# A change to a kernel

A Trainium2 kernel in raw Bass. Each change is traced through the code before it is run; then its result is given, and at the end why.

## The inputs

From the reference program:

~~~python
D_MODEL = 1024
BATCH = 1
SEQ = 256
DEPTH = 2
N_HEADS = 16
HEAD_DIM = D_MODEL // N_HEADS
N_KV_GROUPS = 4
HEADS_PER_GROUP = N_HEADS // N_KV_GROUPS
N_BRANCH = 3
CMP_LEN = 32
CMP_STRIDE = 16
CMP_HIDDEN = 4 * HEAD_DIM
SLC_LEN = 64
SLC_TOP_N = 16
WINDOW = 512
Q_BLOCK = 64
D_FF = 2816
CONV_WIDTH = 3
RMS_EPS = 1e-6
NEG_INF = -1e30
FORCE_SCORE = 1e30
GRID_W = 64
CTX_LEN = 256
N_MIXERS = 3
Q_BLOCK_2 = 128
ROPE_BASE = 10000.0
NORM_EPS = 1e-6
DIFF_DH = 64
DIFF_HEADS = D_MODEL // (2 * DIFF_DH)
GQA_DH = 128
GQA_HEADS = D_MODEL // GQA_DH
GQA_KV_HEADS = max(GQA_HEADS // 4, 1)
GQA_GROUP = GQA_HEADS // GQA_KV_HEADS
GLA_HEADS = 4
GLA_DK = D_MODEL // 2
GLA_DV = D_MODEL
GLA_DK_H = GLA_DK // GLA_HEADS
GLA_DV_H = GLA_DV // GLA_HEADS
GLA_GATE_RANK = 16
GLA_TAU = 16.0
GLA_CHUNK = 64
FFN_HIDDEN = ((8 * D_MODEL // 3 + 255) // 256) * 256
N_A = len(range(0, DEPTH, N_MIXERS))
N_B = len(range(1, DEPTH, N_MIXERS))
N_C = len(range(2, DEPTH, N_MIXERS))
def setup_inputs(seed=0):
    out = dict(first_inputs(seed))
    for name, value in second_inputs(seed + 1).items():
        if name != "x":
            out[name + "_2"] = value
    return out
def setup_inputs(seed=0):
    import zlib
    import numpy as np
    out = dict(_drawn_inputs(seed))
    spreads = {}
    factors = {'ada_b': 2.814,
     'kv_norm_g': 3.07,
     'kv_ada_b': 8.0,
     'cmp_pos': 3.199,
     'ada_b_2': 5.0,
     'norm1_g_2': 8.0,
     'norm2_g_2': 8.0,
     'diff_q_norm_2': 8.0,
     'diff_k_norm_2': 8.0,
     'diff_lambda_q1_2': 64.0,
     'diff_lambda_k1_2': 64.0,
     'diff_lambda_q2_2': 8.0,
     'diff_lambda_k2_2': 8.0,
     'diff_subln_2': 8.0,
     'gqa_q_norm_2': 8.0,
     'gqa_k_norm_2': 8.0}
    for name, (base, spread) in spreads.items():
        noise = np.random.default_rng([zlib.crc32(name.encode()), seed]).standard_normal(out[name].shape)
        drawn = base * np.exp(spread * noise) if base else spread * noise
        out[name] = jnp.asarray(drawn.astype(out[name].dtype))
    for name, factor in factors.items():
        out[name] = (out[name] * factor).astype(out[name].dtype)
    return out
~~~

## The kernel

This version passes the check below. Parts that the changes do not touch are left out, as marked.

~~~python
from contextlib import ExitStack, contextmanager
import concourse.bass as bass
import numpy as np
from concourse import mybir
F32 = mybir.dt.float32
F32R = mybir.dt.float32r
ALU = mybir.AluOpType
ACT = mybir.ActivationFunctionType
AX_X = mybir.AxisListType.X
P = 128
D = 1024
KC = D // P
# ... lines 13 to 15 left out
UNIT = 2048
WCOL = UNIT // KC
RING = 3
ADA_RING = 2
EPS = 1e-6
DH = 64
HEADS = 16
GROUPS = 4
# ... lines 24 to 32 left out
VEC_UNITS = 4
# ... lines 34 to 41 left out
    def done(self, ins, sem, label=None, by=1):
        ins.then_inc(sem, by)
        self.now[sem.name] = self.now.get(sem.name, 0) + by
        if label is not None:
            assert label not in self.marks, label
            self.marks[label] = self.now[sem.name]
    def at(self, label):
        return 1 if self.known is None else self.known[label]
def trace(nc, t, io, out, stop):
    ctx = ExitStack()
    with ctx:
        def sb(name, shape, dt=F32):
            return ctx.enter_context(nc.sbuf_tensor(name, shape, dt))
        def sem(name):
            return ctx.enter_context(nc.semaphore(name))
# ... lines 57 to 61 left out
        h_hi = sb("h_hi", [P, KC * 512], F32R)
# ... lines 63 to 67 left out
        ident = sb("ident", [P, P])
        ones = sb("ones", [P, P])
        cols = sb("cols", [P, 512])
        modv = sb("modv", [P, 32, 16])
        modc = sb("modc", [P, 3, 16])
        ada_row = sb("ada_row", [P, 512])
# ... lines 74 to 78 left out
        astat = sb("astat", [P, 2, 8, 4])
        bank_all = ctx.enter_context(nc.psum_tensor("bank", [P, 8, 512], F32))
        bank = [bank_all[:, i, :] for i in range(8)]
# ... lines 82 to 87 left out
        w_used = sem("w_used")
# ... lines 89 to 98 left out
        mid_done = sem("mid_done")
        mhi_done = sem("mhi_done")
# ... lines 101 to 107 left out
        pe_s = sem("pe_s")
        dve_s = sem("dve_s")
        act_s = sem("act_s")
        pool_s = sem("pool_s")
# ... lines 112 to 136 left out
        def rv(v):
            return v if v < CMP_AT else v + 1
# ... lines 139 to 142 left out
        def ring_free(n):
            m = n // VEC_UNITS
            v = m if m < CMP_AT else m - 1
            if m != CMP_AT and v in made_by_dve(m + 1):
                return acc_s, 8 * len(made_by_dve(m)) + 2 * (n % VEC_UNITS) + 2
            return ada_used, n + 1 - VEC_UNITS * len(made_by_dve(m))
# ... lines 149 to 155 left out
        def mv(s, j):
            return VECS.index(s["v0"] + j)
# ... lines 158 to 178 left out
        N = dict(unit=0, vec=2, chunk=0, bstep=0, silu=0, step=[0, 0, 0])
        def add(kind, w_in, w_out, T, nvec, v0, g_pre, g_post, weight, steps, parts, bsteps, Td=None):
# ... lines 181 to 195 left out
        half, one = 0.5, 1.0
# ... lines 197 to 245 left out
        for J in range(len(nsa_jobs) + 3):
# ... lines 247 to 265 left out
        class Wide:
# ... lines 267 to 283 left out
            def tiles(w, n):
                return 2 if not w.diff and n < 4 else 4
            def out_bank(w, n, half):
                return bank[2 * (n % 2) + half if w.diff else ((4,), (6,), (7,), (6,), (7, 1), (2, 3))[n][half]]
            def nat(w, n):
                return mid[:, 8192 + n % 2 * D:8192 + n % 2 * D + w.tiles(n) * WCOL]
            def dest(w, n, c):
                return w.qT[:, 2 * n + c, :] if n < 4 else w.kT[:, 2 * (n - 4) + c, :]
# ... lines 292 to 295 left out
        diff_jobs = [(h, tt, 0 if tt < 2 else 2) for h in range(8) for tt in range(4)]
# ... lines 297 to 302 stand in the diff
            return flat_astat[:, J % 4 * 8 + 2:J % 4 * 8 + 3]
        def d_inv(J):
            return flat_astat[:, J % 4 * 8 + 3:J % 4 * 8 + 4]
        def d_den(J, m_):
            return ada_row[:, 128 + 2 * J + m_:129 + 2 * J + m_]
        aT_d = [mid[:, 10240 + b * 512:10240 + (b + 1) * 512] for b in range(2)]
        probs_g = [mid[:, 6144 + b * 512:6144 + (b + 1) * 512] for b in range(2)]
# ... lines 310 to 332 left out
        def h32(s, k, tt):
# ... lines 334 to 345 left out
        def h32_pair(k):
            return mid[:, 6 * D + k * 256:6 * D + (k + 1) * 256].rearrange("p (t c) -> p t c", t=2)
        def xt(s, tt, k):
            return bank[(s["xb"] + 2 * tt + k // 4) % 8][:, k % 4 * P:(k % 4 + 1) * P]
        def xt_pair(c, k):
            z = (4 + 4 * c + k // 4) % 8
            return bank_all[:, z:z + 3:2, k % 4 * P:(k % 4 + 1) * P]
        def h_at(buf, s, k, tt, n=1):
# ... lines 354 to 371 left out
        def pairs_late(s):
            return s["kind"] == "gqa"
# ... lines 374 to 378 left out
        at = [KEEP]
# ... lines 380 to 384 left out
        kT = keep(2, GROUPS, 256).rearrange("p (b g t) -> p b g t", b=2, g=GROUPS)
# ... lines 386 to 407 left out
        qT = mid[:, 2048:4096].rearrange("p (c t) -> p c t", c=KC)
# ... lines 409 to 620 left out
                t.done(g.tensor_tensor(dst, h32_pair(k), hi, ALU.subtract), pool_s, (tag, "lo", k, c))
# ... lines 622 to 640 left out
        def _(act):
            a = nc.scalar
            def split(n, i=None, per=0):
# ... lines 644 to 648 left out
                if n >= RING or i is not None:
                    act.wait_ge(w_used, n - RING + 1 + k)
                a.copy(w_hi[:, s, :], stage[:, s, :]).then_inc(hi_done, 1)
            def mid_split(s, j, i=None, first=False):
                T = s["Td"]
                o = s["slots"]
                slot = j % RING
# ... lines 656 to 662 stand in the diff
                if s["kind"] == "diff" and j == 0:
                    act.wait_ge(act_s, t.at((f"s{s['n']}", "evo", 1)))
                elif s["kind"] == "nsa":
                    act.wait_ge(act_s, t.at((f"s{s['n']}", "o", 2 * j + 1)))
                elif s["kind"] == "gqa" and j == 0:
                    act.wait_ge(act_s, t.at((f"s{s['n']}", "evO", 1)))
                elif s["kind"] not in ("ffn", "conv"):
                    act.wait_ge(act_s, t.at((f"s{s['n']}", "o")))
                elif i is None:
                    act.wait_ge(mid_done, s["c"] + (2 * j + 2 if j < RING else 2 * s["bsteps"]))
                a.copy(h_hi[:, o + slot * 2 * T:o + (slot + 1) * 2 * T], mid[:, bass.ds(c, 2 * T)]).then_inc(mhi_done, 1)
# ... lines 674 to 713 left out
            def affine(s, k):
                tag = f"s{s['n']}"
                act.wait_ge(pe_s, t.at((tag, "tr", 0, k // 4)))
                t.done(a.activation(h32(s, k, 0), xt(s, 0, k), ACT.Identity, scale=modc[:, s["A"], k:k + 1],
                                    bias=modv[:, mv(s, 0), k:k + 1]), act_s, (tag, "h32", k, 0))
            def hi(s, k0, n, tt):
                tag = f"s{s['n']}"
                act.wait_ge(act_s if on_act(s, k0, tt) else dve_s, t.at((tag, "h32", k0 + n - 1, tt)))
# ... lines 722 to 728 stand in the diff
                for tt in (2, 3):
# ... lines 730 to 739 stand in the diff
                    for tt in range(n_prev):
                        y_stats(prev, tt)
# ... lines 742 to 744 left out
                if second_pairs(s):
# ... lines 746 to 751 left out
                    x_norm(prev, s, 2, [lambda k=k: hi_pair(s, k, s["cs"][0]) for k in s["ks"][3:5]])
                    for k in s["ks"][5:]:
                        hi_pair(s, k, s["cs"][0])
# ... lines 755 to 761 stand in the diff
                else:
# ... lines 763 to 765 left out
                    act.wait_ge(dve_s, t.at((tag, "A", 0)))
# ... lines 767 to 804 left out
            def gate(s, tag, c):
                for h in range(2):
                    act.wait_ge(pe_s, t.at((tag, "gate", c, h)))
                    t.done(a.copy(gate_b[:, c, h * 512:(h + 1) * 512], gate_bank(s, h, c)[:, :]), act_s, (tag, "gateb", c, h))
# ... lines 809 to 838 left out
            def nsa_act(s, tag):
                u = s["u"]
                act.wait_ge(dve_s, t.at("q_scale"))
                for n in range(4):
                    split(u + n + AHEAD)
                    for q in range(2):
                        act.wait_ge(*unit_part(s, tag, n, q))
                        t.done(a.activation(qT[:, 2 * n + q, :], bank[2 * (n % 2) + q][:, 0:256], ACT.Copy,
                                            scale=q_scale[:, 2 * n + q:2 * n + q + 1]), act_s, (tag, "ev", n, q))
# ... lines 848 to 851 left out
                for J in range(len(jobs) + 5):
# ... lines 853 to 858 left out
                    if J < len(jobs):
# ... lines 860 to 864 left out
                        else:
                            for r in range(R):
                                ins = a.activation(pr[:, r, 0:nk], pr[:, r, 0:nk], ACT.Exp, scale=-1.0,
                                                   bias=n_stat(J, 0)[:, r:r + 1], accum_out=n_stat(J, 1)[:, r:r + 1])
                        t.done(ins, act_s, (tag, "exp", J))
                    if 0 <= J - 3 < len(jobs):
# ... lines 871 to 875 left out
                        act.wait_ge(pe_s, t.at((tag, "slot", n)))
                        t.done(a.copy(pT[i % 2][0:w, 0, :], bank[4 + n % 2][0:w, :]), act_s, (tag, "evac", n))
                    if J == 12:
# ... lines 879 to 884 stand in the diff
                for n in range(s["units"] + 1):
                    if n < s["units"]:
# ... lines 887 to 893 stand in the diff
                                if 2 <= n:
                                    act.wait_ge(pe_s, t.at((tag, "ut", n - 2)))
                                dst = w.nat(n)[:, half * 512:(half + 1) * 512]
# ... lines 897 to 900 left out
                            t.done(a.copy(dst, b), act_s, (tag, "ev", n, half))
                        if n < w.nk:
                            if n:
# ... lines 904 to 947 stand in the diff
                        h = jobs[J - 4][0]
                        act.wait_ge(pe_s, t.at((tag, "pv", J - 4)))
                        t.done(a.copy(w.qT[:, h, :], bank[6 + h % 2][:, :]), act_s, (tag, "evO", h))
                        act.wait_ge(act_s, t.at((tag, "evO", h)))
# ... lines 952 to 976 stand in the diff
                        t.done(a.copy(pT_g[i % 2], bank[2 + i % 2][:, :]), act_s, (tag, "evT", i))
# ... lines 978 to 991 left out
            for si, s in enumerate(subs):
# ... lines 993 to 1032 left out
                if s["kind"] in ("ffn", "conv"):
                    for k in range(s["Td"] // 256):
                        gate(s, tag, k)
                    if T == 512:
                        mid_split(s, 0)
                def turn_over(j, i):
                    if i is not None or j + 1 < s["bsteps"]:
# ... lines 1040 to 1046 stand in the diff
                    if j == s["bsteps"] - 1 and i is None and early_half(nxt):
                        act.wait_ge(w_used, s["u"] + s["units"] + j - 1)
                        hi_pair(nxt, nxt["ks"][5], nxt["cs"][0])
# ... lines 1050 to 1054 left out
        def _(dve):
# ... lines 1056 to 1062 left out
            def mid_split(s, j, i=None):
                T = s["Td"]
                o = s["slots"]
                slot = j % RING
                c = 2 * j * T if i is None else i * (2 * RING * T) + 2 * j * T
                r = slice(o + slot * 2 * T, o + (slot + 1) * 2 * T)
                dve.wait_ge(mhi_done, s["b"] + j + 1 + (0 if i is None else i * RING))
                v.tensor_tensor(h_lo[:, r], mid[:, bass.ds(c, 2 * T)], h_hi[:, r].bitcast(F32), ALU.subtract).then_inc(mlo_done, 1)
# ... lines 1071 to 1127 left out
                    t.done(v.scalar_tensor_tensor(out=modc[:, s["A"], 8 * st:8 * st + 8], in0=modv[:, mv(s, 1), 8 * st:8 * st + 8],
                                                  scalar=1.0, in1=g, op0=ALU.add, op1=ALU.mult), dve_s, (tag, "A", st))
# ... lines 1130 to 1193 left out
                t.done(v.tensor_scalar(h32(s, k, tt), xt(s, tt, k), modc[:, s["A"], k:k + 1], modv[:, mv(s, 0), k:k + 1], ALU.mult, ALU.add),
                       dve_s, (tag, "h32", k, tt))
# ... lines 1196 to 1201 left out
                t.done(v.tensor_scalar(h32_pair(k), xt_pair(c, k), modc[:, s["A"], 8 * c + k:8 * c + k + 1],
                                       modv[:, mv(s, 0), 8 * c + k:8 * c + k + 1], ALU.mult, ALU.add), dve_s, (tag, "h32", k, c))
# ... lines 1204 to 1208 left out
                t.done(v.tensor_tensor(dst, h32_pair(k), hi, ALU.subtract), dve_s, (tag, "lo", k, c))
# ... lines 1210 to 1215 left out
            def late_pairs(s):
                for k in s["ks"]:
                    affine_pair(s, k, s["cs"][1])
# ... lines 1219 to 1271 left out
            def gate(s, tag, st):
                if st == 0:
                    dve.wait_ge(ada_col, rv(mv(s, 2)) + 1)
                gv = modv[:, mv(s, 2), 8 * st:8 * st + 8]
                if s["post"]:
                    t.done(v.scalar_tensor_tensor(out=modc[:, 2, 8 * st:8 * st + 8], in0=gv, scalar=s["weight"],
                                                  in1=cols[:, s["g_post"]:s["g_post"] + 8], op0=ALU.mult, op1=ALU.mult), dve_s, (tag, "G", st))
# ... lines 1279 to 1343 left out
                            t.done(v.tensor_tensor(pr[:, :, 0:nk], pr[:, :, 0:nk], least, ALU.subtract), dve_s, (tag, "bias", J))
# ... lines 1345 to 1374 left out
            def wide_dve(s, tag):
# ... lines 1376 to 1390 left out
                neg = flat_diag[:, 256:256 + 2 * dh].rearrange("p (x a q) -> p x a q", a=2, q=q4)[:, :, 0]
# ... lines 1392 to 1407 left out
                    t.done(ins, dve_s, (tag, "tables", k))
# ... lines 1409 to 1416 stand in the diff
                        nat = w.nat(n)
# ... lines 1418 to 1438 left out
                        t.done(v.tensor_tensor(x, t1, t2, ALU.add), dve_s, (tag, "rope", n))
# ... lines 1440 to 1445 left out
            def diff_dve(s, tag, w):
                jobs = diff_jobs
                def osum(h):
                    dve.wait_ge(act_s, t.at((tag, "osq", h)))
                    t.done(v.reduce_sum(ada_row[:, 4 * h:4 * h + 4], silu_t[:, h % 2, :].rearrange("p (t d) -> p t d", t=4), AX_X), dve_s, (tag, "osum", h))
                for J in range(len(jobs) + 1):
                    if J < len(jobs):
                        h, tt, k0 = jobs[J]
                        b, nk = J % 2, (4 - k0) * P
# ... lines 1455 to 1461 stand in the diff
                        i = J - 1
                        nk = (4 - jobs[i][2]) * P
                        p0, p1 = probs_d[(i + 2) % 4][0][:, 0:nk], probs_d[(i + 2) % 4][1][:, 0:nk]
                        dve.wait_ge(act_s, t.at((tag, "exp", i)))
                        t.done(v.reciprocal(d_inv(i), d_den(i, 1)), dve_s, (tag, "inv", i))
                        dve.wait_ge(dve_s, t.at((tag, "inv", i)))
                        t.done(v.scalar_tensor_tensor(out=d_coef(i), in0=d_inv(i), scalar=NEG_LAM, in1=d_den(i, 0), op0=ALU.mult, op1=ALU.mult), dve_s, (tag, "coef", i))
                        dve.wait_ge(dve_s, t.at((tag, "coef", i)))
                        t.done(v.scalar_tensor_tensor(out=p0, in0=p1, scalar=d_coef(i), in1=p0, op0=ALU.mult, op1=ALU.add), dve_s, (tag, "p", i))
# ... lines 1471 to 1486 stand in the diff
            def gqa_dve(s, tag, w):
                jobs = gqa_jobs
                for J in range(len(jobs) + 1):
# ... lines 1490 to 1494 left out
                        t.done(v.tensor_scalar(astat[:, b, 1, 0:1], astat[:, b, 0, 0:1], -1.0, None, ALU.mult), dve_s, (tag, "neg", J))
                    if 0 <= J - 1:
                        i = J - 1
                        b = i % 2
                        dve.wait_ge(act_s, t.at((tag, "exp", i)))
# ... lines 1500 to 1514 left out
            for si, s in enumerate(subs):
# ... lines 1516 to 1525 left out
                if s["kind"] == "ffn":
                    def step(j, i=None):
                        split(u + 2 * j + 2, i, 6)
                        split(u + 2 * j + 3, i, 6)
                        if j == 10 and T == 512:
# ... lines 1531 to 1536 stand in the diff
                            else:
                                dve.wait_ge(w_used, u + 2 * j + 2 + k)
                            o = (2 * j + q) * T if i is None else i * (6 * T) + (2 * j + q) * T
                            v.tensor_tensor(mid[:, bass.ds(o, T)], silu_t[:, q, 0:T], bank[up_bank(s, j, i) + 2 + q][:, 0:T], ALU.mult).then_inc(mid_done, 1)
# ... lines 1541 to 1567 left out
                elif s["kind"] == "conv":
                    w0 = col_at["a_conv"]
                    for j in range(4):
# ... lines 1571 to 1577 left out
                        for q in range(2):
# ... lines 1579 to 1603 left out
                            else:
                                dve.wait_ge(w_used, u + 3 * j + 3)
                            v.tensor_tensor(mid[:, k * T:(k + 1) * T], y1, bank[6 + q][:, 0:256], ALU.mult).then_inc(mid_done, 1)
# ... lines 1607 to 1613 left out
                    continue
                elif s["kind"] == "nsa":
# ... lines 1616 to 1622 stand in the diff
                        mid_split(s, j + 1, i)
                    if i is not None or j + AHEAD < s["bsteps"]:
# ... lines 1625 to 1643 left out
        def _(pe):
# ... lines 1645 to 1663 left out
            def vec_sum(vi, i=None, z=5, o=0):
                k = 0 if i is None else i
                if vi or i is not None:
                    pe.wait_ge(ada_col, rv(vi) + k)
                pe.wait_ge(ada_rowed, rowed(rv(vi)) + k)
# ... lines 1669 to 1671 left out
            def acc_sum(vi, z, i=None):
                pe.wait_ge(acc_s, acc_base(vi) + (8 if i is None else i * 8))
                pe.wait_ge(ada_col, rv(vi) + (0 if i is None else i - 1))
                for st in range(streams(vi)):
                    for c in range(KC):
                        if is_late(vi):
                            o = 32 * st + 4 * c
                            ins = m.matmul(bank[z][:, o:o + 4], acc[st][:, c * P:(c + 1) * P], ones[:, 0:4], start=True, stop=True)
# ... lines 1680 to 1686 stand in the diff
                        if k < KC:
                            pe.wait_ge(act_s, t.at((f"s{s['n']}", "hi", group_of(s, k, 1), 1)))
                            h0 = s["hb"] + k * T
                            wh = w_hi[:, slot, k * WCOL + q * P:k * WCOL + (q + 1) * P]
                            wl = w_lo[:, slot, k * WCOL + q * P:k * WCOL + (q + 1) * P]
                            m.matmul(dst[:, 0:T], wh, h_hi[:, h0:h0 + T], start=(k == 0), stop=False)
                            m.matmul(dst[:, 0:T], wl, h_hi[:, h0:h0 + T], start=False, stop=False)
                        if k:
                            if lo_second(s, k - 1, 0):
                                pe.wait_ge(dve_s, t.at((f"s{s['n']}", "lo", 4, 0)))
                            pe.wait_ge(pool_s, t.at(lo_mark(s, k - 1)))
                            h0 = s["hb"] + (k - 1) * T
                            wh = w_hi[:, slot, (k - 1) * WCOL + q * P:(k - 1) * WCOL + (q + 1) * P]
                            ins = m.matmul(dst[:, 0:T], wh, h_lo[:, h0:h0 + T], start=False, stop=(k == KC))
                    return ins
                for k in ks:
                    if first:
                        pe.wait_ge(pool_s, t.at(lo_mark(s, k)))
                    h0 = s["hb"] + k * T
                    wh = w_hi[:, slot, k * WCOL + q * P:k * WCOL + (q + 1) * P]
                    wl = w_lo[:, slot, k * WCOL + q * P:k * WCOL + (q + 1) * P]
# ... lines 1708 to 1713 stand in the diff
                lo_s = pool_s if c == s["cs"][0] else dve_s
                if first:
                    pe.wait_ge(dve_s, t.at((tag, "h32", ks[3], c)))
# ... lines 1717 to 1735 left out
            def first_step_pairs(s):
                u = s["u"]
                for c in s["cs"]:
                    for part in range(2):
# ... lines 1740 to 1743 left out
                        for q in range(2):
                            first = part == 0 and q == 0
# ... lines 1746 to 1756 left out
            def gate(s, tag, c):
                if s["post"]:
                    gv = modc[:, 2, 8 * c:8 * c + 8]
                    pe.wait_ge(dve_s, t.at((tag, "G", c)))
                else:
                    gv = modv[:, mv(s, 2), 8 * c:8 * c + 8]
                    pe.wait_ge(ada_col, max(rv(mv(s, 2)), rv(s["v"] + 2) if s["dv"] else 0) + 1)
                for h in range(2):
                    if c:
                        pe.wait_ge(act_s, t.at((tag, "gateb", c - 1, h)))
                    for k in range(4):
                        ins = m.transpose(gate_bank(s, h, c)[:, k * P:(k + 1) * P], gv[:, 4 * h + k:4 * h + k + 1].broadcast_to([P, P]), ident[:, :])
                    t.done(ins, pe_s, (tag, "gate", c, h))
            def down(s, tag, after, after_s):
                T = s["Td"]
                n_tiles = T // P
                nb = s["bsteps"]
                o = s["slots"]
                u = s["u"] + s["units"]
# ... lines 1776 to 1783 stand in the diff
                    pe.wait_ge(mlo_done, s["b"] + j + 1 + k)
                def products(j, i, tt, kcs=(0, 1), halves=((0, 1),)):
                    slot, ms = (u + j) % RING, j % RING
                    for hs in halves:
                        for kc in kcs:
                            first = i is None and j == 0 and kc == 0
                            last = j == nb - 1 and kc == 1 and i is None
# ... lines 1791 to 1800 left out
                def step(j, i):
                    ready(j, i)
# ... lines 1803 to 1808 stand in the diff
                            pe.wait_ge(act_s, t.at((tag, "o", 2 * GROUPS - 1)))
                        ins = products(j, i, tt)
                    ins.then_inc(w_used, 1)
# ... lines 1812 to 1818 left out
                if s["dv"]:
                    for j in range(2, nb - 2):
                        step(j, None)
                        if j == 2 and s["nvec"] == 5:
                            pe.wait_ge(mid_done, s["c"] + 2 * nb)
# ... lines 1824 to 1829 left out
                for tt in range(n_tiles):
                    for j in range(nb - 2, nb):
                        if tt == 0:
                            ready(j)
                        last = tt == n_tiles - 1 and j == nb - 1
# ... lines 1835 to 1925 left out
            def nsa_pe(s, tag):
# ... lines 1927 to 1952 left out
                for J in range(len(jobs) + 4):
# ... lines 1954 to 1987 left out
                    if 0 <= J - 4 < len(jobs):
# ... lines 1989 to 2003 left out
                                               tile_position=(0, 64 * e))
# ... lines 2005 to 2010 stand in the diff
                        ins = rows_product(s, tag, w.out_bank(n, 1)[:, tt % 2 * WCOL:(tt % 2 + 1) * WCOL], (u + n) % RING, tt, WCOL, n == 0 and tt == 2)
# ... lines 2012 to 2016 left out
                for n in range(s["units"] + 1):
                    if n < s["units"]:
# ... lines 2019 to 2026 stand in the diff
                                pe.wait_ge(act_s, t.at((tag, "ev", n - 2, half)))
                            ins = rows_product(s, tag, w.out_bank(n, half)[:, tt % 2 * WCOL:(tt % 2 + 1) * WCOL],
                                               (u + n) % RING, tt, WCOL, n == 0 and tt % 2 == 0)
                            if tt == order[-1]:
                                ins.then_inc(w_used, 1)
                            elif tt % 2:
                                t.done(ins, pe_s, (tag, "pu", n))
# ... lines 2034 to 2068 stand in the diff
                        src, dst = (probs_d[(i + 2) % 4][0], bank[4 + i % 2]) if w.diff else (probs_g[i % 2], bank[2 + i % 2])
                        pe.wait_ge(dve_s, t.at((tag, "p", i)))
# ... lines 2071 to 2075 left out
                    if w.diff and J == len(jobs) + 2:
                        pe.wait_ge(act_s, t.at((tag, "exp", len(jobs) - 1)))
                        gate(s, tag, 0)
                    if 0 <= J - lag - 1:
                        i = J - lag - 1
                        h, tt, k0 = jobs[i]
# ... lines 2082 to 2127 left out
            for si, s in enumerate(subs):
                tag = f"s{si}"
                u, c, T = s["u"], s["c"], s["T"]
                def up_step(j, i, parts, banks, first, also=None):
                    k = 0 if i is None else i * 3
                    for part in range(parts):
                        n = u + parts * j + part
                        pe.wait_ge(lo_done, n + 1 + k * parts)
                        for q in range(2):
                            if s["kind"] == "ffn":
                                if part == 0 and (s["sc"] + 2 * j + q >= 2 or i is not None):
                                    pe.wait_ge(silu_done, s["sc"] + 2 * j + q - 1 + 2 * k)
                                if part == 1 and (c + 2 * j + q >= 2 or i is not None):
                                    pe.wait_ge(mid_done, c + 2 * j + q - 1 + 2 * k)
                            elif j:
                                if part < 2:
# ... lines 2144 to 2150 stand in the diff
                                    f()
                if s["kind"] == "ffn":
                    def block3(j0, i):
                        for j in range(3):
                            first = i is None and j == 0
# ... lines 2156 to 2158 left out
                            if after_kv(s) and i is None:
                                kv_tag = f"s{s['n'] - 1}"
                                also = ({(0, 1): (lambda: pe.wait_ge(act_s, t.at((kv_tag, "ev", 5, 0))),)},
# ... lines 2162 to 2220 left out
    half = dh // 2
# ... lines 2222 to 2241 left out
~~~

## The check

Each version is built for the chip and then run in the instruction-level simulator with its race detector on. The run must end, and the outputs must be finite and agree with the reference within bounds. A version can fail by a data race, a semaphore race, a deadlock, NaN or inf, wrong values, a read of memory that it has not written, or a refusal by the build. The simulator fills memory that was never written with NaN and refuses most reads of bytes that still belong to an earlier tile.

## Change 1, to the kernel above

~~~diff
--- before.py
+++ after.py
@@ -297,6 +297,8 @@
         gqa_jobs = [(h, tt, 0) for h in range(8) for tt in range(2)]
         probs_d = [[mid[:, 8192 + b * D + m_ * 512:8192 + b * D + (m_ + 1) * 512] for m_ in range(2)] for b in range(2)]
         probs_d += [[gate_b[:, b, m_ * 512:(m_ + 1) * 512] for m_ in range(2)] for b in range(2)]
+        def d_bank(J):
+            return 2 * (J % 2) + (4 if J < 2 else 0)
         def d_max(J, m_=slice(0, 2)):
             return flat_astat[:, J % 4 * 8:J % 4 * 8 + 2][:, m_]
         def d_coef(J):
@@ -656,7 +658,13 @@
                 c = 2 * j * T if i is None else i * (2 * RING * T) + 2 * j * T
                 k = 0 if i is None else i * RING
                 u = s["u"] + s["units"] + j
-                if s["T"] == 512 and j == 0 and i is None:
+                if s["T"] == 512 and s["kind"] == "ffn" and j == 0 and i is None:
+                    act.wait_ge(pe_s, t.at((f"s{s['n']}", "freed")))
+                    act.wait_ge(mid_done, s["c"] + 2)
+                elif s["T"] == 512 and s["kind"] == "ffn" and j == 1:
+                    act.wait_ge(w_used, u - 1)
+                    act.wait_ge(mid_done, s["c"] + 2 * s["bsteps"])
+                elif s["T"] == 512 and j == 0 and i is None:
                     act.wait_ge(w_used, u)
                 elif j >= RING or i is not None:
                     act.wait_ge(w_used, u - RING + 1 + k)
@@ -722,7 +730,7 @@
                 t.done(a.copy(h_group(h_hi, s, k0, n, tt), h32_group(s, k0, n, tt)), act_s, (tag, "hi", k0, tt))
             def hi_pair(s, k, c):
                 tag = f"s{s['n']}"
-                act.wait_ge(dve_s, t.at((tag, "h32", k, c)))
+                act.wait_ge(act_s if pairs_late(s) and c == s["cs"][1] else dve_s, t.at((tag, "h32", k, c)))
                 dst = h_at(h_hi, s, k, 2 * c, 2).rearrange("p (t c) -> p t c", t=2)
                 t.done(a.copy(dst, h32_pair(k)), act_s, (tag, "hi", k, c))
             def first_half(prev, s):
@@ -730,10 +738,17 @@
                     x_norm(prev, s, tt)
                 for k in s["ks"][0:5]:
                     hi_pair(s, k, 1)
-            def late_pairs(s):
+            def late_pairs(s, ks):
+                tag, c = f"s{s['n']}", s["cs"][1]
                 act.wait_ge(w_used, s["u"])
-                for k in s["ks"]:
-                    hi_pair(s, k, s["cs"][1])
+                for k in ks:
+                    if pairs_late(s):
+                        for tt in (2 * c, 2 * c + 1):
+                            act.wait_ge(pe_s, t.at((tag, "tr", tt, k // 4)))
+                        act.wait_ge(pool_s, t.at((tag, "lo", k, s["cs"][0])))
+                        t.done(a.activation(h32_pair(k), xt_pair(c, k), ACT.Identity, scale=modc[:, s["A"], 8 * c + k:8 * c + k + 1],
+                                            bias=modv[:, mv(s, 0), 8 * c + k:8 * c + k + 1]), act_s, (tag, "h32", k, c))
+                    hi_pair(s, k, c)
             def boundary(prev, s):
                 n_prev = prev["Td"] // P if prev and prev["bsteps"] else 0
                 if s is None:
@@ -755,7 +770,7 @@
                     split(nu + 1)
                     x_norm(prev, s, 3)
                     if not pairs_late(s):
-                        late_pairs(s)
+                        late_pairs(s, s["ks"])
                     return
                 if n_prev:
                     split(nu)
@@ -879,6 +894,14 @@
                         mid_split(s, 0)
             def wide_act(s, tag):
                 w, u = Wide(s), s["u"]
+                def turned(i):
+                    act.wait_ge(pe_s, t.at((tag, "ut", i)))
+                    for c in range(2):
+                        k = w.tiles(i) * P
+                        if w.diff and i == 0 and c == 0:
+                            act.wait_ge(*ring_free(rv(s["v"] - 1) * VEC_UNITS + 3))
+                        ins = a.copy(w.dest(i, c), bank[4 + c][:, 0:k])
+                    t.done(ins, act_s, (tag, "evu", i))
                 if w.diff:
                     act.wait_ge(dve_s, t.at((tag, "lsum")))
                     t.done(a.activation(stat[:, 28:30], stat[:, 28:30], ACT.Exp), act_s, (tag, "lexp"))
@@ -887,7 +910,17 @@
                         split(u + n + AHEAD)
                         nt = w.tiles(n)
                         halves = (1, 0) if w.diff and n < 2 else range(nt // 2)
+                        if w.diff and n == s["units"] - 1:
+                            diff_exp(tag, 0)
+                            diff_exp(tag, 1)
                         for half in halves:
+                            if not w.diff and n == 5:
+                                if half == 0:
+                                    turned(w.nk - 2)
+                                else:
+                                    turned(w.nk - 1)
+                                    gqa_exp(tag, 0)
+                                    gqa_exp(tag, 1)
                             act.wait_ge(*unit_part(s, tag, n, half == halves[-1]))
                             b = w.out_bank(n, half)[:, :]
                             if n < w.nk:
@@ -904,44 +937,52 @@
                                 act.wait_ge(dve_s, t.at((tag, "rsum", n - 1)))
                             act.wait_ge(act_s, t.at((tag, "ev", n, halves[-1])))
                             t.done(a.activation(w.sq[:, 0:nt * WCOL], w.nat(n), ACT.Square), act_s, (tag, "sq", n))
-                            if n == 3 and pairs_late(s):
-                                late_pairs(s)
+                            if 0 < n < 4 and pairs_late(s):
+                                late_pairs(s, s["ks"][3 * n - 3:3 * n])
                             act.wait_ge(dve_s, t.at((tag, "rmean", n)))
                             k = nt * w.hh
                             t.done(a.activation(flat_astat[:, 32:32 + k], flat_astat[:, 16:16 + k], ACT.Sqrt), act_s, (tag, "rroot", n))
                     i = n - 2
-                    if 0 <= i < w.nk:
-                        act.wait_ge(pe_s, t.at((tag, "ut", i)))
-                        for c in range(2):
-                            k = w.tiles(i) * P
-                            if w.diff and i == 0 and c == 0:
-                                act.wait_ge(*ring_free(rv(s["v"] - 1) * VEC_UNITS + 3))
-                            ins = a.copy(w.dest(i, c), bank[4 + c][:, 0:k])
-                        t.done(ins, act_s, (tag, "evu", i))
+                    if 0 <= i < (w.nk if w.diff else w.nk - 2):
+                        turned(i)
                 if w.diff:
                     diff_act(s, tag, w)
                 else:
                     gqa_act(s, tag, w)
+            def diff_exp(tag, J):
+                h, tt, k0 = diff_jobs[J]
+                nk = (4 - k0) * P
+                act.wait_ge(dve_s, t.at((tag, "neg", J)))
+                if J >= 4:
+                    act.wait_ge(pe_s, t.at((tag, "jt", J - 4)))
+                for m_ in range(2):
+                    ins = a.activation(probs_d[(J + 2) % 4][m_][:, 0:nk], bank[d_bank(J) + m_][:, 0:nk], ACT.Exp,
+                                       bias=d_max(J, slice(m_, m_ + 1)), accum_out=d_den(J, m_))
+                t.done(ins, act_s, (tag, "exp", J))
+            def gqa_exp(tag, J):
+                b = J % 2
+                act.wait_ge(dve_s, t.at((tag, "neg", J)))
+                if J >= 2:
+                    act.wait_ge(pe_s, t.at((tag, "jt", J - 2)))
+                t.done(a.activation(probs_g[b], bank[b][:, :], ACT.Exp, bias=astat[:, b, 1, 0:1],
+                                    accum_out=astat[:, b, 2, 0:1]), act_s, (tag, "exp", J))
             def diff_act(s, tag, w):
                 jobs = diff_jobs
+                def root(a0, a1):
+                    act.wait_ge(dve_s, t.at((tag, "omean", a0)))
+                    t.done(a.activation(ada_row[:, 64 + a0:64 + a1], ada_row[:, 32 + a0:32 + a1], ACT.Sqrt, scale=1.0 / P), act_s, (tag, "oroot", a0))
                 for J in range(len(jobs) + 4):
                     if 0 <= J - 3 < len(jobs):
                         i = J - 3
                         nk = (4 - jobs[i][2]) * P
                         act.wait_ge(pe_s, t.at((tag, "jt", i)))
                         t.done(a.copy(aT_d[i % 2][:, 0:nk], bank[4 + i % 2][:, 0:nk]), act_s, (tag, "evT", i))
-                    if J < len(jobs):
-                        h, tt, k0 = jobs[J]
-                        b, nk = J % 2, (4 - k0) * P
-                        act.wait_ge(dve_s, t.at((tag, "neg", J)))
-                        if J >= 4:
-                            act.wait_ge(pe_s, t.at((tag, "jt", J - 4)))
-                        for m_ in range(2):
-                            ins = a.activation(probs_d[(J + 2) % 4][m_][:, 0:nk], bank[2 * b + m_][:, 0:nk], ACT.Exp,
-                                               bias=d_max(J, slice(m_, m_ + 1)), accum_out=d_den(J, m_))
-                        t.done(ins, act_s, (tag, "exp", J))
+                    if 2 <= J < len(jobs):
+                        diff_exp(tag, J)
                     if J == len(jobs):
                         table(ACT.Sqrt)
+                    if J == len(jobs) + 1:
+                        root(0, 28)
                     if J == len(jobs) + 2:
                         gate(s, tag, 0)
                     if 0 <= J - 4 and jobs[J - 4][1] == 3:
@@ -952,25 +993,19 @@
                         if h >= 2:
                             act.wait_ge(dve_s, t.at((tag, "osum", h - 2)))
                         t.done(a.activation(silu_t[:, h % 2, :], w.qT[:, h, :], ACT.Square), act_s, (tag, "osq", h))
-                act.wait_ge(dve_s, t.at((tag, "omean")))
-                t.done(a.activation(ada_row[:, 64:96], ada_row[:, 32:64], ACT.Sqrt, scale=1.0 / P), act_s, (tag, "oroot"))
-                gate(s, tag, 1)
                 for h in range(8):
+                    if h == 2:
+                        mid_split(s, 0)
+                        gate(s, tag, 1)
+                        root(28, 32)
                     act.wait_ge(pe_s, t.at((tag, "ot", h)))
                     t.done(a.activation(mid[:, h * 512:(h + 1) * 512], bank[h % 4][:, :], ACT.Copy, scale=SUBLN), act_s, (tag, "evo", h))
-                    if h == 3:
-                        mid_split(s, 0)
                 t.marks[(tag, "o")] = t.now["act_s"]
             def gqa_act(s, tag, w):
                 jobs = gqa_jobs
                 for J in range(len(jobs) + 3):
-                    if J < len(jobs):
-                        b = J % 2
-                        act.wait_ge(dve_s, t.at((tag, "neg", J)))
-                        if J >= 2:
-                            act.wait_ge(pe_s, t.at((tag, "jt", J - 2)))
-                        t.done(a.activation(probs_g[b], bank[b][:, :], ACT.Exp, bias=astat[:, b, 1, 0:1],
-                                            accum_out=astat[:, b, 2, 0:1]), act_s, (tag, "exp", J))
+                    if 2 <= J < len(jobs):
+                        gqa_exp(tag, J)
                     if 0 <= J - 2 < len(jobs):
                         i = J - 2
                         act.wait_ge(pe_s, t.at((tag, "jt", i)))
@@ -1040,7 +1075,7 @@
                         mid_split(s, j + 1, i)
                     if i is not None or j + AHEAD < s["bsteps"]:
                         split(s["u"] + s["units"] + j + AHEAD, i, RING)
-                    if j == 0 and i is None and s["kind"] in ("nsa", "gqa"):
+                    if j == 1 and i is None and s["kind"] in ("nsa", "gqa"):
                         gate(s, tag, 0)
                     if j == 1 and i is None and early_half(nxt):
                         first_half(s, nxt)
@@ -1409,8 +1444,6 @@
                 make_tables(0)
                 for n in range(s["units"]):
                     split(u + n + AHEAD)
-                    if n == 3 and pairs_late(s):
-                        late_pairs(s)
                     if n < w.nk:
                         nt = w.tiles(n)
                         k = nt * hh
@@ -1455,7 +1488,7 @@
                         dve.wait_ge(pe_s, t.at((tag, "s", J)))
                         if J >= 4:
                             dve.wait_ge(dve_s, t.at((tag, "p", J - 4)))
-                        t.done(v.reduce_max(d_max(J), bank_all[:, 2 * b:2 * b + 2, 0:nk], AX_X, negate=True), dve_s, (tag, "neg", J))
+                        t.done(v.reduce_max(d_max(J), bank_all[:, d_bank(J):d_bank(J) + 2, 0:nk], AX_X, negate=True), dve_s, (tag, "neg", J))
                     if J == len(jobs):
                         gate(s, tag, 0)
                     if 0 <= J - 1:
@@ -1471,16 +1504,25 @@
                     if J >= 8 and J % 4 == 0:
                         osum((J - 8) // 4)
                 gate(s, tag, 1)
-                d0 = ada_row[:, 128:192].rearrange("p (j m) -> p j m", m=2)[:, :, 0]
-                t.done(v.tensor_tensor(ada_row[:, 32:64], d0, d0, ALU.mult), dve_s, (tag, "d2"))
-                osum(7)
-                dve.wait_ge(dve_s, t.at((tag, "osum", 7)))
-                dve.wait_ge(dve_s, t.at((tag, "d2")))
-                t.done(v.scalar_tensor_tensor(out=ada_row[:, 32:64], in0=ada_row[:, 32:64], scalar=EPS * P, in1=ada_row[:, 0:32], op0=ALU.mult, op1=ALU.add), dve_s, (tag, "omean"))
-                dve.wait_ge(act_s, t.at((tag, "oroot")))
-                t.done(v.reciprocal(ada_row[:, 96:128], ada_row[:, 64:96]), dve_s, (tag, "oinv"))
-                dve.wait_ge(dve_s, t.at((tag, "oinv")))
+                def means(a0, a1):
+                    d0 = ada_row[:, 128 + 2 * a0:128 + 2 * a1].rearrange("p (j m) -> p j m", m=2)[:, :, 0]
+                    t.done(v.tensor_tensor(ada_row[:, 32 + a0:32 + a1], d0, d0, ALU.mult), dve_s, (tag, "d2", a0))
+                    dve.wait_ge(dve_s, t.at((tag, "osum", (a1 - 1) // 4)))
+                    dve.wait_ge(dve_s, t.at((tag, "d2", a0)))
+                    t.done(v.scalar_tensor_tensor(out=ada_row[:, 32 + a0:32 + a1], in0=ada_row[:, 32 + a0:32 + a1], scalar=EPS * P, in1=ada_row[:, a0:a1],
+                                                  op0=ALU.mult, op1=ALU.add), dve_s, (tag, "omean", a0))
+                def inverses(a0, a1):
+                    dve.wait_ge(act_s, t.at((tag, "oroot", a0)))
+                    t.done(v.reciprocal(ada_row[:, 96 + a0:96 + a1], ada_row[:, 64 + a0:64 + a1]), dve_s, (tag, "oinv", a0))
+                    dve.wait_ge(dve_s, t.at((tag, "oinv", a0)))
+                means(0, 28)
+                inverses(0, 28)
                 for h in range(8):
+                    if h == 4:
+                        osum(7)
+                        means(28, 32)
+                    if h == 7:
+                        inverses(28, 32)
                     o = w.qT[:, h, :].rearrange("p (t d) -> p t d", t=4)
                     rs = ada_row[:, 96 + 4 * h:100 + 4 * h].unsqueeze(2).broadcast_to([P, 4, P])
                     t.done(v.tensor_tensor(o, o, rs, ALU.mult), dve_s, (tag, "on", h))
@@ -1531,6 +1573,8 @@
                             gate(s, tag, 1)
                         for q in range(2):
                             k = 0 if i is None else i * 6
+                            if q and j == 10 and T == 512:
+                                mid_split(s, 0)
                             dve.wait_ge(silu_done, s["sc"] + 2 * j + q + 1 + k)
                             if q == 0:
                                 dve.wait_ge(part_done[1], s["sb"][1] + j + 1 + (0 if i is None else i * 3))
@@ -1616,7 +1660,7 @@
                     nsa_dve(s, tag)
                 elif s["kind"] in ("diff", "gqa"):
                     wide_dve(s, tag)
-                if s["kind"] in ("diff", "gqa") or T == 512:
+                if s["kind"] in ("diff", "gqa"):
                     mid_split(s, 0)
                 def turn_over(j, i):
                     if i is not None or j + 1 < s["bsteps"]:
@@ -1680,7 +1724,7 @@
                         else:
                             ins = m.transpose(bank[z + 2 * st + c // 4][:, c % 4 * P:(c % 4 + 1) * P], acc[st][:, c * P:(c + 1) * P], ident[:, :])
                 ins.then_inc(ada_sum, 1)
-            def cols_product(s, dst, slot, q, first=False):
+            def cols_product(s, dst, slot, q, first=False, last=False):
                 T, ks = s["T"], s["ks"]
                 if first and T == 256:
                     for k in range(KC + 1):
@@ -1708,6 +1752,8 @@
                     m.matmul(dst[:, 0:T], wh, h_hi[:, h0:h0 + T], start=(k == ks[0]), stop=False)
                     m.matmul(dst[:, 0:T], wh, h_lo[:, h0:h0 + T], start=False, stop=False)
                     ins = m.matmul(dst[:, 0:T], wl, h_hi[:, h0:h0 + T], start=False, stop=(k == ks[-1]))
+                    if last and k == 1:
+                        t.done(ins, pe_s, (f"s{s['n']}", "freed"))
                 return ins
             def pair_product(s, dst, slot, q, c, first, between=()):
                 tag, T, ks = f"s{s['n']}", s["T"], s["ks"]
@@ -1776,8 +1822,6 @@
                 pe.wait_ge(ada_col, rv(s["v"] + (0 if s["kind"] == "conv" else 2 if s["dv"] else s["nvec"] - 1)) + 1)
                 if s["kind"] in ("ffn", "conv"):
                     pe.wait_ge(act_s, t.at((tag, "gateb", T // 256 - 1, 1)))
-                if T == 512 and s["kind"] == "ffn":
-                    pe.wait_ge(mid_done, s["c"] + 2 * s["bsteps"])
                 def ready(j, i=None):
                     k = 0 if i is None else i * RING
                     pe.wait_ge(lo_done, u + j + 1 + k)
@@ -1803,6 +1847,8 @@
                     for tt in range(n_tiles):
                         if s["kind"] == "diff" and j == 0 and tt == 2:
                             pe.wait_ge(act_s, t.at((tag, "o")))
+                        if s["kind"] == "ffn" and T == 512 and i is None and j == 0 and tt == 2:
+                            pe.wait_ge(mid_done, s["c"] + 2 * nb)
                         if s["kind"] == "conv" and j == 0 and tt == 1:
                             pe.wait_ge(mid_done, s["c"] + 8)
                         if s["kind"] == "nsa" and j == 0 and tt == 1:
@@ -2005,6 +2051,26 @@
                         t.done(ins, pe_s, (tag, "pv", i))
             def wide_pe(s, tag):
                 w, u = Wide(s), s["u"]
+                def turned(i):
+                    pe.wait_ge(dve_s, t.at((tag, "rope", i)))
+                    if i:
+                        pe.wait_ge(act_s, t.at((tag, "evu", i - 1)))
+                    for c in range(2):
+                        for tt in range(w.tiles(i)):
+                            o = tt * WCOL + c * P
+                            ins = m.transpose(bank[4 + c][:, tt * P:(tt + 1) * P], w.nat(i)[:, o:o + P], ident[:, :])
+                    t.done(ins, pe_s, (tag, "ut", i))
+                def scores(J):
+                    h, tt, k0 = jobs[J]
+                    if w.diff:
+                        for m_ in range(2):
+                            r = slice(64 * m_, 64 * m_ + 64)
+                            ins = m.matmul(bank[d_bank(J) + m_][:, 0:(4 - k0) * P], w.qT[r, h, tt * P:(tt + 1) * P],
+                                           w.kT[r, h, k0 * P:512], start=True, stop=True)
+                    else:
+                        ins = m.matmul(bank[J % 2][:, :], w.qT[:, h, tt * P:(tt + 1) * P], w.kT[:, h // 4, :], start=True, stop=True)
+                    t.done(ins, pe_s, (tag, "s", J))
+                jobs = diff_jobs if w.diff else gqa_jobs
                 def context_part(n):
                     pe.wait_ge(lo_done, u + n + 1)
                     for tt in (2, 3):
@@ -2019,8 +2085,20 @@
                         pe.wait_ge(lo_done, u + n + 1)
                         nt = w.tiles(n)
                         order = (0, 1) if w.diff and n < 2 else range(nt)
+                        if w.diff and n == s["units"] - 1:
+                            pe.wait_ge(act_s, t.at((tag, "evu", w.nk - 1)))
+                            scores(0)
+                            scores(1)
                         for tt in order:
                             half = tt // 2
+                            if not w.diff and n == 5:
+                                if tt in (1, 2):
+                                    turned(w.nk - 3 + tt)
+                                if tt == 3:
+                                    pe.wait_ge(act_s, t.at((tag, "ev", 4, 1)))
+                                    pe.wait_ge(act_s, t.at((tag, "evu", w.nk - 1)))
+                                    scores(0)
+                                    scores(1)
                             if n == 4 and tt == 2 and not w.diff:
                                 pe.wait_ge(pool_s, t.at(lo_mark(s, s["ks"][-1], s["cs"][1])))
                             if n >= 2 and tt % 2 == 0 and half < w.tiles(n - 2) // 2:
@@ -2034,35 +2112,17 @@
                             if not w.diff and n < 2 and tt == 0:
                                 turn(s, 2 + n)
                     i = n - 2
-                    if 0 <= i < w.nk:
-                        pe.wait_ge(dve_s, t.at((tag, "rope", i)))
-                        if i:
-                            pe.wait_ge(act_s, t.at((tag, "evu", i - 1)))
-                        for c in range(2):
-                            for tt in range(w.tiles(i)):
-                                o = tt * WCOL + c * P
-                                ins = m.transpose(bank[4 + c][:, tt * P:(tt + 1) * P], w.nat(i)[:, o:o + P], ident[:, :])
-                        t.done(ins, pe_s, (tag, "ut", i))
+                    if 0 <= i < (w.nk if w.diff else w.nk - 2):
+                        turned(i)
                 n = s["units"] - 1
                 for k in (n - 1, n):
                     pe.wait_ge(act_s, t.at((tag, "ev", k, 1)))
-                pe.wait_ge(act_s, t.at((tag, "evu", w.nk - 1)))
-                jobs = diff_jobs if w.diff else gqa_jobs
                 lag = 3 if w.diff else 2
                 for J in range(len(jobs) + lag + 1):
-                    if J < len(jobs):
-                        h, tt, k0 = jobs[J]
-                        b = J % 2
-                        if J >= 2:
+                    if 2 <= J < len(jobs):
+                        if not w.diff or J >= 4:
                             pe.wait_ge(act_s, t.at((tag, "exp", J - 2)))
-                        if w.diff:
-                            for m_ in range(2):
-                                r = slice(64 * m_, 64 * m_ + 64)
-                                ins = m.matmul(bank[2 * b + m_][:, 0:(4 - k0) * P], w.qT[r, h, tt * P:(tt + 1) * P],
-                                               w.kT[r, h, k0 * P:512], start=True, stop=True)
-                        else:
-                            ins = m.matmul(bank[b][:, :], w.qT[:, h, tt * P:(tt + 1) * P], w.kT[:, h // 4, :], start=True, stop=True)
-                        t.done(ins, pe_s, (tag, "s", J))
+                        scores(J)
                     if 0 <= J - lag < len(jobs):
                         i = J - lag
                         h, tt, k0 = jobs[i]
@@ -2144,7 +2204,8 @@
                                     pe.wait_ge(dve_s, t.at((tag, "v", 2 * (j - 1) + q)))
                                 else:
                                     pe.wait_ge(mid_done, c + 2 * (j - 1) + q + 1)
-                            ins = cols_product(s, bank[banks[part] + q], n % RING, q, first and part == 0 and q == 0)
+                            ins = cols_product(s, bank[banks[part] + q], n % RING, q, first and part == 0 and q == 0,
+                                               s["kind"] == "ffn" and T == 512 and i is None and j == 10 and part == 1 and q == 1)
                             ins.then_inc(w_used if q else part_done[part], 1)
                             if also:
                                 for f in also.get((part, q), ()):
~~~

### Trace

1. Inventory.
- `d_bank`: jobs 0 and 1 get banks 4,5 and 6,7. Later jobs alternate 0,1 and 2,3.
- ACT `mid_split`: new waits for a T=512 ffn at j=0 (`freed`, `mid_done`) and j=1.
- ACT `hi_pair`/`late_pairs`: gqa affines of the second chunk move from DVE to ACT, reading `xt_pair`, writing `h32_pair`, spread over units 1 to 3.
- ACT/PE `turned`: gqa's last two turns move into unit 5.
- `diff_exp`/`gqa_exp`/`scores`: jobs 0 and 1 move into the last unit.
- diff norm: columns 0:28 and 28:32 are handled apart. ACT `gate(s, tag, 1)` and `mid_split(s, 0)` move to h==2.
- nsa/gqa ACT gate moves from j=0 to j=1.
- DVE `mid_split(s, 0)` for T=512 ffn moves before the last `mid` product.
- PE: `freed` mark; the full `mid_done` wait moves to tt==2.

2. ffn start. Can slot 0 be overwritten while h is read? Slot 0 covers `2 * T` = 1024 columns of h_hi, which is h for k=0 and 1 if `hb` equals `slots`. `freed` sits on the third matmul of k==1 in part 1, q=1, j=10. Matmuls complete in order, so if `ks` gives 0 before 1, all reads of k=0,1 are past. `ks` and `hb` are set in unprinted lines. `t.done` and `w_used` would meet on one instruction only if `ks` ended in 1. h_lo is written after `mhi_done`, later still.

3. Does that start deadlock? At j=10, q=1 DVE waits for `mhi_done`. ACT's copy needs both silus of j=10, the gates, `freed` and `mid_done` c+2. PE's j=10, part 1, q=1 asks for `mid_done` c+20, made by j=9. With `post` set the PE gate needs `G` 1, and the DVE `gate(s, tag, 1)` stands before the q loop; otherwise the PE gate waits for `ada_col`. The old full `mid_done` wait stood after the gates in `down`, so nothing printed ties the gates to c+21. No cycle appears.

4. The down banks: step 0 writes tiles 0 and 1 before `mid_done` reaches c+22. j=10's up banks `up_bank + 2 + q` must lie among the tile 2,3 banks. That mapping is not printed; the wait at tt==2 fits it. `ready` keeps the operand side ordered through `mlo_done`.

5. j==1 branch: it has no `i is None`. If a rolled down loop ran with j+1=1 on a T=512 ffn, the wait `w_used, u - 1` would be static and slot 1 could be overwritten under PE. The `s["dv"]` branch calls `step(j, None)`, which is unrolled. Whether a T=512 ffn ever rolls with that j is in left-out lines. For i None, `u - 1` is s.u+units, so all up units are finished before slot 1 is overwritten. This remains an open place, without a printed failure.

6. Late pairs. At n=1 ACT waits for `tr` of tt 2 and 3; PE issues those turns in units 0 and 1 after tt 0, with no need of ACT's later work. The destination `h32_pair(k)` was read by ACT's hi and Pool's lo of the first chunk; the wait on Pool's `lo` (k, cs[0]) follows both. Is modc's second stream ready? ACT has passed `rsum` n-1 on DVE, later in DVE's stream than the A computation as printed. hi waits on act_s with the mark ACT made. PE's first late use at n==4, tt==2 still waits for the last Pool lo. ACT may read PSUM and write SBUF, with [P,1] scale and bias, so the operands are legal. Pool's own wait before the late lo is unprinted; a wait on `hi` carries `h32`.

7. gqa unit 5 (units=6, nk=5). PE: tt0, `turned(3)`, tt1 (`pu` 5), `turned(4)`, tt2, wait for `ev` (4,1) and `evu` 4, scores 0 and 1, tt3. ACT: `turned(3)`, evacuate half 0, `turned(4)`, exp 0, exp 1, evacuate half 1. `turned(3)` on PE needs `evu` 2, which ACT gives at the end of n=4. `turned(4)` needs `evu` 3, given before ACT waits for `pu`. Exps need `neg`, for which DVE has only its n=5 split first, and ACT's matching split heads the iteration. Every wait points backward.

8. gqa memory. Scores use banks 0 and 1. Bank 1 held unit 4's half 1, covered by `ev` (4,1). Bank 0 held x turned, whose last reader precedes the Pool lo that PE waited for. tt3's start flag in bank 3 clears bits only, and tt2's group there is complete. `probs_g` at mid 6144:7168 overlaps `h32_pair(0..3)`; exp follows `s`, which follows PE's wait for the last late lo. The overlap is ordered.

9. diff jobs 0 and 1. At n=11, output banks are 2 and 3, n=10's are 0 and 1, so 4 to 7 do not meet them. Banks 4,5 are free by `evu` 7. The probabilities are `probs_d[2]`, `probs_d[3]`, in gate_b, whose older readers come before DVE's `neg`. d_max for 0 and 1 sits at 0:2 and 8:10, outside the columns that ACT's `rroot` reads and writes, at 16 and up. Main loop: J=2,3 score banks 0 to 3 after both final `ev` waits; J=4 waits exp 2 for bank 0, J=5 exp 3 for bank 2. pv in bank 6 first comes at J=4, after exp 2 and therefore exp 1. Turns into bank 4 at J=3 follow `p` 0, after exp 0. The reused banks have ordered owners.

10. diff norm. `means(0, 28)` needs osum 6, issued at DVE J=32 from osq 6 at ACT J=31. ACT's root(0,28) is at J=33, so no circle. Head 6 reads 120:124, inside the first inverse; head 7 reads 124:128, written by inverses(28,32) at h==7. osum 7 at h==4 needs osq 7 (ACT J=35). ACT root(28,32) at h==2 needs `omean` 28, for which DVE needs only `on` 0 to 3 first. This holds.

11. ACT's gate 1 now follows `ot` 0 and 1. PE's gate 0 waits for the last exp, hinting at score banks. If PE waited for gateb 1 before `ot` 0, ACT would hang at h=0. If that wait stands at h==2 for banks 2,3, all is well, which matches the place h==2. Those PE lines are left out. `mid_split` at h==2 reads mid 0:1024, and waits for `evo` 1: sufficient.

12. The gate at j=1: its split needs step 0 only, and `down` demands `gateb` just for ffn and conv. DVE's dropped T==512 call leaves ffn served at j==10 and diff/gqa served after `wide_dve`.

13. Weighing: no printed line produces a fault. Open places are the gateb wait before `ot`, the unguarded j==1 branch, and the ffn tile banks. The riskiest new access is exp 0 into `probs_g` over `h32_pair`, closed by `pe.wait_ge(pool_s, t.at(lo_mark(s, s["ks"][-1], s["cs"][1])))`. The forecast is a pass, with a hang or race in the unseen places as the remainder.

Verdict before the run: it passes the check (chance of passing: 77 in 100).

### Result

The version passed the check. It also gave the right result on a Trainium2 chip.

## Why change 1 passed

A near version failed with a data race:

~~~text
RaceCondition: Single-core race (core 0)
WRITE(h_hi) without proper synchronization with prior op READ(h_hi) which is PE instruction #10325, but this WRITE is only synchronized with PE instructions through #10322.
Prior Instruction I-18874 :  PE Matmult out=[dt.float32@bank_set+1536:[[4096, 128], [1, 512]]] in=[dt.float32r@h_hi_set+1024:[[4096, 128], [1, 512]], dt.float32r@w_lo_set+4736:[[6144, 128], [1, 128]]] start_tensor_calc=False stop_tensor_calc=False tile_size=(128, 128) tile_position=(0, 0) 
[cut]
~~~

From that version to this one:

~~~diff
--- before.py
+++ after.py
@@ -662,4 +662,7 @@
                     act.wait_ge(pe_s, t.at((f"s{s['n']}", "freed")))
                     act.wait_ge(mid_done, s["c"] + 2)
+                elif s["T"] == 512 and s["kind"] == "ffn" and j == 1:
+                    act.wait_ge(w_used, u - 1)
+                    act.wait_ge(mid_done, s["c"] + 2 * s["bsteps"])
                 elif s["T"] == 512 and j == 0 and i is None:
                     act.wait_ge(w_used, u)
~~~

The easiest place to break is the slot-1 half of `mid_split` for the T=512 ffn. Slot 0 may go early, behind the `freed` mark, because it covers only h_hi columns 0 to 1023, the hidden state for k=0 and 1. Slot 1 covers 1024 to 2047, which is k=2 and 3, and the `freed` mark says nothing about those.

The near version lacks the `j == 1` branch. There j=1 meets neither `j == 0` nor `j >= RING`, so that branch chain gives no wait on the last up product. Its race is a WRITE of h_hi against a matmul reading h_hi at +1024 with w_lo at +4736 (slot 2, k=2, q=1), output in bank 3. The write was ordered only through #10322; the read is #10325. With three matmuls per k, #10322 is the third of k=1, the instruction that carries `freed`, and #10325 the third of k=2. The message does not name the writer; likely it is ACT's copy for j=1.

Here `act.wait_ge(w_used, u - 1)` with j=1 waits for s.u + units, the count given by the last matmul of the last up unit, and matmuls complete in program order (a TensorE skill page). The `mid_done` wait for c + 22 reaches the same point through DVE's own `w_used` wait. The rule is a write after a read, shown by the code and the message.

The trace in hindsight. The forecast was right. Step 5 decided it: "all up units are finished before slot 1 is overwritten" is exactly what the near version lost. Step 2's layout is borne out by the message: h_hi+1024 is k=2 with `hb` at 0. Steps 2, 4, 5, 6, 8 and 11 rested partly on left-out lines: `ks` and `hb`, the tile banks, a rolled loop, Pool's wait, the x banks, and the `gateb` wait before `ot`. The pass settles for the simulated run that step 11's hang and step 4's bank clash do not occur. Step 5's rolled j=1 case was either absent or harmless in this run; the printed code does not say which.

To carry over. When a buffer is handed over in parts behind an early mark placed inside a matmul sequence, check each ring slot's first overwrite against the last read of that slot's own columns. A mark after k=1 frees slot 0 only, and the first trips below `RING` may fall through every wait.
